# A change to a kernel

A Trainium2 kernel in Tile. Each change is traced through the code before it is run; then its result is given, and at the end why.

## The inputs

From the reference program:

~~~python
D_MODEL = 1024
BATCH = 1
SEQ = 256
DEPTH = 2
GRID_W = 64
CTX_LEN = 256
NORM_EPS = 1e-6
N_BRANCH = 3
D_BRANCH = D_MODEL
D_RNN = D_BRANCH
LRU_BLOCKS = 8
LRU_BLOCK_W = D_RNN // LRU_BLOCKS
LRU_C = 8.0
RNN_CONV = 4
D_HYENA = D_BRANCH
HYENA_ORDER = 2
HYENA_SHORT = 3
HYENA_BANDS = 16
HYENA_EMB = 2 * HYENA_BANDS + 1
HYENA_FFN = 64
HYENA_MIN_DECAY = 3.07
HYENA_MAX_DECAY = 15.35
D_SSM = D_BRANCH
SSM_HEAD_DIM = 64
SSM_HEADS = D_SSM // SSM_HEAD_DIM
SSM_GROUPS = 2
SSM_STATE = 128
SSM_CONV = 4
SSM_CHUNK = 128
D_XBC = D_SSM + 2 * SSM_GROUPS * SSM_STATE
D_FF = -(-8 * D_MODEL // (3 * 256)) * 256
IN_SIZES = (D_RNN, D_RNN, (HYENA_ORDER + 1) * D_HYENA, D_SSM, D_XBC + 2 * SSM_HEADS, N_BRANCH * D_MODEL)
D_IN = sum(IN_SIZES)
kernel_name = 'hybrid_rglru_hyena_ssd_prefix_block'
~~~

The reference program's inputs, by name, type and shape:

~~~text
x: float32 [1, 256, 1024]
c: float32 [1, 1024]
ctx: float32 [1, 256, 1024]
c_ctx: float32 [1024]
w_mod: float32 [2, 1024, 6144]
b_mod: float32 [2, 6144]
norm_mix: float32 [2, 1024]
norm_ffn: float32 [2, 1024]
w_in: float32 [2, 1024, 10784]
rnn_conv_w: float32 [2, 4, 1024]
rnn_conv_b: float32 [2, 1024]
rnn_gate_a_w: float32 [2, 2, 8, 128, 128]
rnn_gate_a_b: float32 [2, 2, 1024]
rnn_gate_x_w: float32 [2, 2, 8, 128, 128]
rnn_gate_x_b: float32 [2, 2, 1024]
rnn_lambda: float32 [2, 2, 1024]
hy_short_w: float32 [2, 3, 3072]
hy_short_b: float32 [2, 3072]
hy_w1: float32 [2, 33, 64]
hy_b1: float32 [2, 64]
hy_w2: float32 [2, 64, 64]
hy_b2: float32 [2, 64]
hy_w3: float32 [2, 64, 4096]
hy_freq: float32 [2, 64]
hy_decay: float32 [2, 4096]
hy_bias: float32 [2, 2, 1024]
ssm_conv_w: float32 [2, 4, 1536]
ssm_conv_b: float32 [2, 1536]
ssm_a_log: float32 [2, 2, 16]
ssm_dt_bias: float32 [2, 2, 16]
ssm_d: float32 [2, 16]
ssm_norm: float32 [2, 1024]
w_branch: float32 [2, 3, 1024, 1024]
w_out: float32 [2, 1024, 1024]
w_up: float32 [2, 1024, 5632]
w_down: float32 [2, 2816, 1024]
final_norm: float32 [1024]
~~~

## The kernel

This version passes the check below. Parts that the changes do not touch are left out, as marked.

~~~python
import math
from contextlib import ExitStack
import numpy as np
import concourse.bass as bass
import concourse.tile as tile
from concourse import mybir
F32 = mybir.dt.float32
F32R = mybir.dt.float32r
AF = mybir.ActivationFunctionType
ALU = mybir.AluOpType
PSUM = bass.MemoryType.PSUM
DRAM = bass.MemoryType.DRAM
P = 128
DEPTH = 2
NEG = -1.0e30
DEBUG = False
SPLIT_LAG = 4
D = 1024
KT = D // P
NTOK = 256
T = 2 * NTOK
GW = 64
GR = NTOK // GW
EPS = 1e-6
NFF = 22
FF_PARTS = ((0, 8), (8, 8), (16, 6))
LRU_C = 8.0
MT_RX, MT_RG, MT_Z, MT_P1, MT_P2, MT_SZ, MT_X, MT_B, MT_C, MT_GT, MT_DT = 0, 8, 16, 24, 32, 40, 48, 56, 58, 60, 84
NMT = 85
COLS = (
# ... lines 31 to 36 left out
COL_OFF = {}
# ... lines 38 to 41 left out
NCOL = _o
class Flow:
    def __init__(self, blk):
        self.b = blk
        self.tiles = []
        self.pos = self.ndma = self.nsplit = 0
        self.gens = []
        self.res = {}
        self.raw = {}
        self.split = {}
        self.held = set()
    def add(self, key, src, spans, n, kt=KT, need=None):
        self.tiles.append((key, src, spans, n, kt, need))
    def spawn(self, gen):
        self.gens.append([gen, 0])
        return gen
    def mark(self, key, val=True):
        self.res[key] = val
    def prefetch(self):
# ... lines 61 to 84 left out
    def gens_step(self):
        for g in list(self.gens):
# ... lines 87 to 93 left out
            while True:
# ... lines 95 to 107 left out
                if isinstance(w, int) or w not in self.res:
                    break
    def busy(self, gens):
        live = [g[0] for g in self.gens]
        return any(g in live for g in gens)
    def drain(self, gens):
        n = 0
        if DEBUG:
            print("drain", self.b.l, self.pos, [(g[0].__name__, g[1]) for g in self.gens])
        while self.busy(gens):
            self.gens_step()
            n += 1
            assert n < 1000, [g[1] for g in self.gens]
        if DEBUG:
            print('   steps', n)
# ... lines 123 to 152 left out
    def run(self, key):
        while True:
            k = self.tiles[self.pos][0]
            self.tile()
            if k == key:
                return
class Block:
    def __init__(self, tc, a, out, es):
        self.tc = tc
        self.nc = tc.nc
        self.a = a
        self.out = out
        self.es = es
        self.f = Flow(self)
        self.ring = (3, 2)
        self.l = 0
    def pool(self, name, bufs=1, space=None, es=None):
        es = es or self.es
        if space is None:
            return es.enter_context(self.tc.tile_pool(name=name, bufs=bufs))
        return es.enter_context(self.tc.tile_pool(name=name, bufs=bufs, space=space))
    @staticmethod
    def t(pool, shape, tag, dt=F32, bufs=None):
        return pool.tile(list(shape), dt, tag=tag, name=tag, bufs=bufs)
    def mm(self, out, lhsT, rhs, start=True, stop=True):
        self.nc.tensor.matmul(out=out, lhsT=lhsT, rhs=rhs, start=start, stop=stop)
    def tr(self, out, in_):
        n = in_.shape[0]
        self.nc.tensor.transpose(out, in_, self.ident[0:n, 0:n])
    def act(self, out, in_, func=AF.Identity, bias=None, scale=None):
        kw = {}
        if bias is not None:
            kw["bias"] = bias
        if scale is not None:
            kw["scale"] = scale
        self.nc.scalar.activation(out=out, in_=in_, func=func, **kw)
    def tt(self, out, in0, in1, op, eng=None):
        (eng or self.nc.vector).tensor_tensor(out=out, in0=in0, in1=in1, op=op)
    def stt(self, out, in0, scalar, in1, op0, op1):
        self.nc.vector.scalar_tensor_tensor(out=out, in0=in0, scalar=scalar, in1=in1, op0=op0, op1=op1)
    def ts(self, out, in0, s1, op0, s2=None, op1=None):
        if op1 is None:
            self.nc.vector.tensor_scalar(out=out, in0=in0, scalar1=s1, scalar2=None, op0=op0)
        else:
            self.nc.vector.tensor_scalar(out=out, in0=in0, scalar1=s1, scalar2=s2, op0=op0, op1=op1)
    def col(self, name, i=0, n=1, rows=P):
        o, w = COL_OFF[name]
        return self.pp[:rows, o + i:o + i + n]
    def pc(self):
        return self.t(self.ps_c, [P, T], "c")
    def setup(self):
        nc, a, t = self.nc, self.a, self.t
        self.cp = self.pool("cp")
        self.base = self.pool("base")
        self.ps_mm = self.pool("ps_mm", 3, PSUM)
        self.ps_a = self.pool("ps_a", 2, PSUM)
        self.ps_b = self.pool("ps_b", 1, PSUM)
        self.ps_c = self.pool("ps_c", 2, PSUM)
        self.dram = self.pool("dram", 1, DRAM)
        cp = self.cp
        cs = t(cp, [P, 2 * KT], "cs")
# ... lines 214 to 235 left out
            nc.gpsimd.dma_start(out=pp, in_=a["cols"][l])
            modt = t(cp, [P, 6, KT, 2], f"modt{l}")
            self.pps.append(pp)
            self.modts.append(modt)
    def add_in(self, mt, key, lo=0, perm=False):
        spans = [(lo, T)]
        if perm:
            spans = [(s, e) for s, e in ((lo, NTOK), (max(lo, NTOK), T)) if s < e]
        out = []
        for s, e in spans:
            cm = perm and s >= NTOK
            def pick(name, s=s, e=e, cm=cm):
                def f(k):
                    v = getattr(self, name)[:, k, s:e]
                    return v.rearrange("p (r w) -> p w r", r=GR) if cm else v
                return f
            view = (lambda o: o.rearrange("p (w r) -> p w r", r=GR)) if cm else (lambda o: o)
            out.append((s - lo, e - lo, view, pick("hhi"), pick("hlo")))
        self.f.add(key, self.a["w_in"][self.l, mt], out, T - lo)
    def add_plain(self, key, src, n, rhi, rlo, kt=KT, need=None):
        self.f.add(key, src, [(0, n, lambda o: o, rhi, rlo)], n, kt, need)
    def mod_part(self, l, q):
        ps = self.t(self.ps_b, [P, T], "b")
        sts = []
        def load(k):
            st = self.t(self.wm, [P, KT * P], "wm", bufs=self.nwm)
            self.wmq.dma_start(out=st, in_=self.a["w_mod"][l, q, k])
            sts.append(st)
        for k in range(self.nwm - 1):
            load(k)
        yield self.modstep
        for k in range(KT):
            if k + self.nwm - 1 < KT:
                load(k + self.nwm - 1)
            for j in range(4):
                self.mm(ps[32 * j:32 * j + 32, 0:256], self.silc[:, k], sts[k][:, 256 * j:256 * j + 256],
                        start=(k == 0), stop=(k == KT - 1))
            yield self.modstep
        row = self.t(self.base, [P, 256], "btmp", bufs=3)
        self.act(row, ps[:, 0:256])
        yield 2
        pt = self.t(self.ps_b, [P, T], "b")
        for h in range(2):
            self.tr(pt[:, h * P:h * P + P], row[:, h * P:h * P + P])
        o, _ = COL_OFF["b_mod"]
        bm = self.pps[l][:, o + q * KT:o + q * KT + KT]
        for h in range(2):
            src = pt[:, h * P:h * P + P].rearrange("p (j s) -> p j s", j=4)[:, :, 0:2]
            dst = self.modts[l][:, q].rearrange("p (j h) s -> p h j s", h=2)[:, h]
            b = bm.rearrange("p (j h) -> p h j", h=2)[:, h].unsqueeze(2).to_broadcast([P, 4, 2])
            self.tt(dst, src, b, ALU.add)
    def mods(self, l, qs):
        for q in qs:
            yield from self.mod_part(l, q)
    def rms_r(self, sq_sum, n, f=1.0, keep=True):
        nb = n // P
        ps = self.pc()
        for b in range(nb):
            self.mm(ps[:, b:b + 1], sq_sum[:, b * P:b * P + P], self.ones[:, 0:1])
        rc = self.t(self.base, [P, 4], "rc")
        self.act(rc[:, 0:nb], ps[:, 0:nb], AF.Sqrt, bias=self.epsc, scale=f / D)
        self.nc.vector.reciprocal(out=rc[:, 0:nb], in_=rc[:, 0:nb])
        r = self.t(self.base, [P, T], "nr")
        for b in range(nb):
            self.ts(r[:, b * P:b * P + P], self.ident, rc[:, b:b + 1], ALU.mult)
        ps = self.pc()
        self.mm(ps[:, 0:n], self.ones, r[:, 0:n])
        if not keep:
            return ps
        self.act(r[:, 0:n], ps[:, 0:n])
        return r
    def sq_acc(self, acc, k, xs):
        for s, x in enumerate(xs):
            sl = slice(s * NTOK, s * NTOK + NTOK)
            if k == 0:
                self.act(acc[:, sl], x, AF.Square)
            else:
                sq = self.t(self.base, [P, T], "btmp", bufs=3)
                self.act(sq[:, sl], x, AF.Square)
                self.tt(acc[:, sl], acc[:, sl], sq[:, sl], ALU.add)
    def g_sumsq(self, x, acc):
        yield 6
        for k in range(KT):
            self.sq_acc(acc, k, [x[0][:, k], x[1][:, k]])
            yield 1
    def g_norm(self, xs, mi, acc, qsh, wname, hi, lo):
        am = self.t(self.base, [P, KT, 2], "am")
        w = self.col(wname, 0, KT).unsqueeze(2).to_broadcast([P, KT, 2])
        self.stt(am, self.modt[:, qsh + 1], 1.0, w, ALU.add, ALU.mult)
        r = self.rms_r(acc, NTOK * len(xs), keep=False)
        for k in range(KT):
            tmp = self.t(self.base, [P, T], "btmp", bufs=3)
            for s, x in enumerate(xs):
                sl = slice(s * NTOK, s * NTOK + NTOK)
                self.stt(tmp[:, sl], x[:, k], am[:, k, mi[s]:mi[s] + 1], r[:, sl], ALU.mult, ALU.mult)
            for s, x in enumerate(xs):
                sl = slice(s * NTOK, s * NTOK + NTOK)
                sh = self.modt[:, qsh, k, mi[s]:mi[s] + 1]
                self.act(hi[:, k, sl], tmp[:, sl], AF.Identity, bias=sh)
                self.stt(lo[:, k, sl], tmp[:, sl], sh, hi[:, k, sl].bitcast(F32), ALU.add, ALU.subtract)
            yield 1
# ... lines 337 to 350 left out
    def silu2(self, out, x):
        n = x.shape[-1]
        th = self.t(self.ssd_pool, [P, T], "th")
        self.act(th[:, 0:n], x, AF.Tanh, scale=0.5)
        self.stt(out, th[:, 0:n], 1.0, x, ALU.add, ALU.mult)
    def conv(self, u, ps, w0, wstep, wname, bcol, taps):
        c = lambda k: self.col(wname, w0 + k * wstep)
        self.act(u, ps, AF.Identity, bias=bcol, scale=c(taps[0][0]))
        uv = u.rearrange("p (s n) -> p s n", n=NTOK)
        pv = ps.rearrange("p (s n) -> p s n", n=NTOK)
        for k, sh in taps[1:]:
            if sh < 0:
                o, i = uv[:, :, -sh:], pv[:, :, 0:NTOK + sh]
            else:
                o, i = uv[:, :, 0:NTOK - sh], pv[:, :, sh:]
            self.stt(o, i, c(k), o, ALU.mult, ALU.add)
    TAPS4 = ((2, 0), (1, -1), (0, -2), (3, 1))
    TAPS3 = ((1, 0), (0, -1), (2, 1))
    def ssd_start(self, last):
        nc, a, t, pl = self.nc, self.a, self.t, self.ssd_pool
        self.yc = (2, 3) if last else (0, 1, 2, 3)
        self.y0 = self.yc[0] * P
        self.ny = len(self.yc) * P
        reset = self.rt("u0", 64)
        nc.gpsimd.dma_start(out=reset, in_=a["reset"])
        self.reset = reset
        mst = self.rt("u1", cols=2 * P + 32)
        nc.gpsimd.dma_start(out=mst, in_=a["masksel"])
        maskr = t(pl, [P, 2, P], "maskr", F32R)
        sel = t(pl, [P, 32], "sel", F32R)
        nc.vector.tensor_copy(maskr.rearrange("p a b -> p (a b)"), mst[:, 0:2 * P])
        nc.vector.tensor_copy(sel, mst[:, 2 * P:2 * P + 32])
        self.maskr, self.sel = maskr, sel
        av = t(pl, [P, 64], "av")
        nc.gpsimd.dma_start(out=av, in_=a["a_log"][self.l].partition_broadcast(P))
        self.act(av, av, AF.Exp)
        self.av = av
        dsk = t(pl, [P, 16], "dsk")
        nc.gpsimd.dma_start(out=dsk, in_=a["ssm_d"][self.l].partition_broadcast(P))
        self.dsk = dsk
        nh = t(self.cp, [P, KT], "nh", bufs=2)
        self.ts(nh, self.col("ssm_norm", 0, KT), 0.5, ALU.mult)
        self.nh = nh
        self.btok = t(pl, [P, 2, 4, P], "btok")
        self.cb = t(pl, [P, 2, self.ny], "cb")
        self.yacc = t(self.base, [P, T], "nacc")
        self.ct, self.xt, self.yi, self.zs = {}, {}, {}, {}
        y = [t(self.base, [P, KT, NTOK], "yc")]
        if not last:
            y.append(t(self.base, [P, KT, NTOK], "yl"))
        self.ys = y
    def rt(self, tag, rows=P, cols=T):
        return self.t(self.rg_pool, [P, T], tag)[0:rows, 0:cols]
    def g_dt(self):
        nc, t, pl = self.nc, self.t, self.ssd_pool
        ps = yield ("dt",)
        dtc = self.rt("w0", 64)
        self.act(dtc, ps[0:64], AF.Identity, bias=self.col("dt_bias", rows=64))
        yield 1
        pt = self.pc()
        for c in range(4):
            self.tr(pt[:, c * 64:c * 64 + 64], dtc[:, c * P:c * P + P])
        w = [self.t(self.rg_pool, [P, 2, T], tag).rearrange("p d t -> p (d t)") for tag in ("r0", "i0", "r1")]
        h = [w[i // 4][:, 256 * (i % 4):256 * (i % 4) + 256] for i in range(12)]
        dtr = h[0]
        self.act(dtr, pt[:, 0:256])
        dtt = t(pl, [P, 4, 64], "dtt")
        yield 1
        self.softplus_cols(h[1:6], dtr, dtt.rearrange("p c h -> p (c h)"))
        dta = h[6].rearrange("p (c h) -> p c h", c=4)
        self.stt(dta, dtt, -1.0, self.av.unsqueeze(1).to_broadcast([P, 4, 64]), ALU.mult, ALU.mult)
        yield 4
        pt2 = self.pc()
        for c in range(4):
            self.tr(pt2[0:64, c * P:c * P + P], dta[:, c])
        acum = self.rt("w1", 64)
        nc.vector.tensor_tensor_scan(out=acum[0:32], data0=self.reset[0:32], data1=pt2[0:32], initial=0.0,
                                     op0=ALU.mult, op1=ALU.add)
        nc.vector.tensor_tensor_scan(out=acum[32:64, ::-1], data0=self.reset[32:64, ::-1], data1=pt2[32:64, ::-1],
                                     initial=0.0, op0=ALU.mult, op1=ALU.add)
        yield 1
        stk = t(pl, [P, T], "stk", F32R)
        self.act(stk[0:64], acum)
        self.tt(stk[64:128], acum, stk[0:64].bitcast(F32), ALU.subtract)
        dg = h[8][0:64].rearrange("p (c h) -> p c h", c=4)
        for c in range(4):
            self.ts(dg[0:32, c], self.ident[0:32, 0:64], acum[0:32, c * P + P - 1:c * P + P], ALU.mult)
            self.ts(dg[32:64, c], self.ident[32:64, 0:64], acum[32:64, c * P:c * P + 1], ALU.mult)
        yield 2
        pe = self.pc()
        self.mm(pe[:, 0:256], self.ones[0:64, :], dg.rearrange("p c h -> p (c h)"))
        pa = self.pc()
        for c in range(4):
            self.tr(pa[:, c * 64:c * 64 + 64], acum[:, c * P:c * P + P])
        dec = t(pl, [P, 4, 64], "dec")
        self.act(dec.rearrange("p c h -> p (c h)"), pe[:, 0:256], AF.Exp)
        aend = h[9].rearrange("p (c h) -> p c h", c=4)
        self.act(aend.rearrange("p c h -> p (c h)"), pe[:, 0:256])
        pav = pa[:, 0:256].rearrange("p (c h) -> p c h", c=4)
        ea = t(pl, [P, 4, 64], "ea")
        self.act(ea, pav, AF.Exp)
        nega = t(pl, [P, 4, 64], "nega")
        self.act(nega, pav, AF.Identity, scale=-1.0)
        yield 1
        wst = t(pl, [P, 4, 64], "wstt")
        self.tt(wst, aend, nega, ALU.add)
        self.act(wst, wst, AF.Exp)
        self.tt(wst, wst, dtt, ALU.mult)
        self.dtt, self.stk, self.dec, self.ea, self.nega, self.wst = dtt, stk, dec, ea, nega, wst
        self.f.mark(("dtok", self.l))
# ... lines 461 to 501 left out
    def g_z(self, j):
        if j > 1:
            yield ("gdone", self.l, j - 2)
        ps = yield ("Z", j)
        zs = self.t(self.ssd_pool, [P, self.ny], "zs", bufs=2)
        self.silu2(zs, ps[:, 0:self.ny])
        self.f.mark(("zok", self.l, j), zs)
# ... lines 509 to 523 left out
        def weigh(n):
            for d in range(2):
                c = order[d][n]
                x = t(pl, [P, 512], "xw", bufs=2)
                self.tt(hd(x), hd(xt[:, c]), sc(self.wst, c, d), ALU.mult, eng=nc.gpsimd)
                xw[d] = x
# ... lines 530 to 565 left out
        em, py, xd = {}, {}, {}
        def weigh(jj, d):
            x = t(pl, [P, nyc, P], "xd", bufs=3)
            h = d * 32 + 8 * g + 2 * jj
            self.tt(x.rearrange("p c (h e) -> p c h e", h=2),
                    xt[:, yc[0]:, jj * P:jj * P + P].rearrange("p c (h e) -> p c h e", h=2),
                    self.dtt[:, yc[0]:, h:h + 2].unsqueeze(3).to_broadcast([P, nyc, 2, 64]), ALU.mult,
                    eng=self.nc.gpsimd)
            xd[jj, d] = x
# ... lines 575 to 615 left out
    def gate(self, j, yt, zs):
        ys = []
        for s0 in range(0, self.ny, NTOK):
            tin, zin = yt[:, s0:s0 + NTOK], zs[:, s0:s0 + NTOK]
            y = self.ys[s0 // NTOK][:, j]
            if s0 + self.y0 >= NTOK:
                self.tt(y.rearrange("p (r w) -> p r w", r=GR), tin.rearrange("p (w r) -> p r w", r=GR),
                        zin.rearrange("p (r w) -> p r w", r=GR), ALU.mult)
            else:
                self.tt(y, tin, zin, ALU.mult)
            ys.append(y)
        self.sq_acc(self.yacc, j, ys)
        if j == KT - 1:
            self.f.mark(("yok", self.l))
    def lru_prep(self):
        t = self.t
        n = 2 * KT
        sp = t(self.cp, [P, n], "sp_lam")
        nl = t(self.cp, [P, n], "sp_nl")
        sc = t(self.cp, [P, 5, n], "sp_sc")
        self.ts(nl, self.col("rnn_lambda", 0, n), -1.0, ALU.mult)
        self.softplus_cols([sc[:, i] for i in range(5)], nl, sp)
        c8 = t(self.cp, [P, n], "c8", bufs=2)
        ch = t(self.cp, [P, n], "ch", bufs=2)
        self.ts(c8, sp, -LRU_C, ALU.mult)
        self.ts(ch, sp, LRU_C / 2, ALU.mult)
        self.c8, self.ch = c8, ch
    def g_lru(self, last, yout):
        nc, t, pl, l = self.nc, self.t, self.rg_pool, self.l
        gp = nc.gpsimd
        y0 = NTOK if last else 0
        n = T - y0
        for pr in range(KT // 2):
# ... lines 649 to 685 left out
            pgs = []
            for j in js:
                ps = yield ("rg", j)
                pgs.append(ps)
            gls = []
            for e in range(2):
                gl = t(pl, [P, n], "gl", bufs=2)
                self.act(gl, pgs[e][:, 0:n], AF.Gelu_apprx_tanh)
                gls.append(gl)
            for e in range(2):
                self.act(rr[e], rr[e], AF.Sqrt)
            yield 1
            for e, j in enumerate(js):
                r, i = rr[e], ii[e]
                for d in range(2):
                    self.stt(r[:, d], aa[e][d], 1.0, r[:, d], ALU.add, ALU.mult)
                self.tt(i, i, r, ALU.mult)
                yield 1
                h, av = r[:, 0], aa[e][0]
                nc.vector.tensor_tensor_scan(out=h, data0=av, data1=i[:, 0], initial=0.0, op0=ALU.mult, op1=ALU.add)
                h, av = r[:, 1], aa[e][1]
                for s in range(2):
                    sl = slice(s * NTOK, s * NTOK + NTOK)
                    ini = 0.0 if s == 0 else h[:, 0:1]
                    nc.vector.tensor_tensor_scan(out=h[:, sl][:, ::-1], data0=av[:, sl][:, ::-1],
                                                 data1=i[:, 1, sl][:, ::-1], initial=ini, op0=ALU.mult, op1=ALU.add)
                self.tt(r[:, 0, y0:T], r[:, 0, y0:T], r[:, 1, y0:T], ALU.add, eng=gp)
                yield 1
                self.tt(gls[e], gls[e], r[:, 0, y0:T], ALU.mult)
                gp.dma_start(out=yout[j][:, 0:n], in_=gls[e])
    def hy_start(self):
        nc, a, t, pl = self.nc, self.a, self.t, self.hy_pool
        inv = t(pl, [P, 4, P], "inv")
        nc.gpsimd.dma_start(out=inv, in_=a["inv"])
        fst = t(pl, [P, 4, P], "t1")
        nc.gpsimd.dma_start(out=fst, in_=a["fwd"])
        fhi = t(pl, [P, 4, P], "fhi", F32R)
        flo = t(pl, [P, 4, P], "flo", F32R)
        self.act(fhi, fst)
        self.tt(flo, fst, fhi.bitcast(F32), ALU.subtract)
        self.inv, self.fhi, self.flo = inv, fhi, flo
    def sin_rr(self, x, q, outs):
        big = 12582912.0
        self.ts(q, x, 1.0 / (2.0 * math.pi), ALU.mult)
        self.ts(q, q, big, ALU.add)
        self.ts(q, q, big, ALU.subtract)
        for c in (6.28125, 1.93500518798828125e-3, 3.0199159819567529e-7):
            self.stt(x, q, -c, x, ALU.mult, ALU.add)
        lim = 3.1415925
        self.ts(x, x, lim, ALU.min, -lim, ALU.max)
        for o in outs:
            self.act(o, x, AF.Sin)
    def g_filters(self, l, fp, sets):
        nc, a, t = self.nc, self.a, self.t
        col = lambda name: self.pps[l][:64, COL_OFF[name][0]:COL_OFF[name][0] + 1]
        emb = t(fp, [33, NTOK], "emb")
        self.wmq.dma_start(out=emb, in_=a["emb"])
        w1 = t(fp, [33, 64], "w1")
        self.wmq.dma_start(out=w1, in_=a["hy_w1"][l])
        w2 = t(fp, [64, 64], "w2")
        self.wmq.dma_start(out=w2, in_=a["hy_w2"][l])
        kbas = t(fp, [P, 5, P], "kbas")
        nc.gpsimd.dma_start(out=kbas, in_=a["kbas"])
        h2 = t(fp, [P, 2, NTOK], "h2")
        fr = col("hy_freq")
        x, q, h1 = (sets[0][0][i][0:64, 0:NTOK] for i in range(3))
        ps = self.pc()
        self.mm(ps[0:64, 0:NTOK], w1, emb)
        self.ts(x, ps[0:64, 0:NTOK], col("hy_b1"), ALU.add, fr, ALU.mult)
        yield 2
        self.sin_rr(x, q, [h1])
        yield 2
        ps = self.pc()
        self.mm(ps[0:64, 0:NTOK], w2, h1)
        self.ts(x, ps[0:64, 0:NTOK], col("hy_b2"), ALU.add, fr, ALU.mult)
        nc.vector.memset(h2, 0.0)
        yield 2
        self.sin_rr(x, q, [h2[0:64, 0], h2[64:128, 1]])
        yield 2
        def work(i):
            for jp in range(i, KT // 2, len(sets)):
                if i:
                    yield 1
                yield from self.filt(l, jp, fp, kbas, h2, *sets[i])
        self.fgens = [self.f.spawn(work(i)) for i in range(len(sets))]
    def slots(self):
        w = [self.t(self.base, [P, KT, T], tag) for tag in ("hhi", "hlo")]
        return [w[i // KT][:, i % KT] for i in range(11)], w[1][:, 3:KT], self.ps_c, "c"
    def filt(self, l, jp, fp, kbas, h2, sl, ks, pool, ptag):
        nc, t = self.nc, self.t
        gp = nc.gpsimd
        pc = lambda: t(pool, [P, T], ptag)
        hv = {(ti, d): sl[2 * ti + d] for ti in range(2) for d in range(2)}
        acc, s0, dcs = sl[4], sl[5], sl[6:8]
        dcy, w3 = sl[8:10], sl[10]
        q = self.wmq
# ... lines 782 to 785 left out
        for n, (d, ti) in enumerate(((0, 0), (0, 1), (1, 0), (1, 1))):
# ... lines 787 to 791 left out
            if ti == 0:
                self.stt(h, ps, self.maska, dc, ALU.mult, ALU.mult)
            else:
                self.tt(h, ps, dc, ALU.mult)
            yield 1
            if n == 0:
                self.act(acc, h, AF.Abs)
            else:
                self.act(dc, h, AF.Abs)
                self.tt(acc, acc, dc, ALU.add)
        a0, a1, b0, b1 = hv[0, 0], hv[0, 1], hv[1, 0], hv[1, 1]
        s1, d0, d1 = dcs[0], dcs[1], b0
# ... lines 804 to 809 left out
        for b in range(4):
            self.mm(pt[:, b:b + 1], acc[:, b * P:b * P + P], self.ones[:, 0:1])
            self.mm(pt[:, 4 + b:5 + b], w3[:, b * P:b * P + P], h2[:, 0, 0:1])
        kc = self.kcol[l][:, jp]
        inv, cb, k0 = kc[:, 0:4], kc[:, 4:8], kc[:, 8:12]
        self.act(k0, pt[:, 4:8])
        self.act(inv, pt[:, 4:8], AF.Abs)
        self.tt(inv, inv, pt[:, 0:4], ALU.add)
        nc.vector.reciprocal(out=inv, in_=inv)
        self.tt(cb, inv, k0, ALU.mult)
        o, _ = COL_OFF["hy_bias"]
        hb = self.pps[l][:, o:o + 2 * KT].rearrange("p (o j) -> p o j", o=2)[:, :, 2 * jp:2 * jp + 2]
# ... lines 822 to 828 left out
        for n, src in enumerate((sp, sm, sp, dm, dp)):
# ... lines 830 to 832 left out
            yield 1
        q.dma_start(out=self.kd[l, jp], in_=ks)
    def load_ks(self, jp, o):
        k = self.t(self.hy_pool, [P, 5, 256], f"ks{o}", bufs=2)
        self.nc.gpsimd.dma_start(out=k, in_=self.kd[self.l, jp][:, :, o * 256:o * 256 + 256])
        self.ks[jp, o] = k
    def g_part(self, u, n, js, w):
        t, pl = self.t, self.hy_pool
# ... lines 841 to 843 left out
        for e, j in enumerate(js):
            ps = yield ("hy", n, j)
            if m is None:
                m = t(pl, [P, 2, NTOK], f"hp{n}", bufs=2)
            ci = n * KT + j
            self.conv(m.rearrange("p s n -> p (s n)")[:, e * w:e * w + w], ps[:, 0:w], ci, 3 * KT, "hy_short_w",
                      self.col("hy_short_b", ci), self.TAPS3)
        self.f.mark(("part", self.l, u, n), m)
    def g_unit(self, u, js, un, jp, yout, last):
        nc, t, pl = self.nc, self.t, self.hy_pool
        rev = slice(NTOK - 1, P - 1, -1)
        w = NTOK if last else T
        for n in range(3):
            self.f.spawn(self.g_part(u, n, js, w))
        if u:
            yield ("udone", self.l, u - 1)
        z = yield ("part", self.l, u, 0)
        spans = [(slice(0, 2), un)] if not last else [(slice(0, 1), 0), (slice(1, 2), 1)]
        for o in range(2):
            sd = t(pl, [P, 2, 2, P], "sd")
# ... lines 864 to 876 left out
            for f, grp, b, src in ((fc, 0, 0, 0), (fc, 1, 1, 1), (fs, 0, 2, 1), (fs, 1, 3, 0)):
                self.mm(f[:, grp], self.fhi[:, b], th[:, src], start=True, stop=False)
                self.mm(f[:, grp], self.fhi[:, b], tl[:, src], start=False, stop=False)
                self.mm(f[:, grp], self.flo[:, b], th[:, src], start=False, stop=True)
            ks = self.ks[jp, o]
            def kv(sl):
                if last:
                    return ks[:, sl]
                return ks[:, sl, un * P:un * P + P].unsqueeze(2).to_broadcast([P, 2, 2, P])
            def fv(f):
                return f if last else f.rearrange("p g (s c) -> p g s c", s=2)
            kr, kq, ki = kv(slice(0, 2)), kv(slice(2, 0, -1)), kv(slice(3, 5))
            pp = t(pl, [P, 2, 256], "pp")
# ... lines 890 to 898 left out
            self.tt(qq, qq, t2, ALU.subtract)
            if (last or un == 1) and jp + 2 < KT // 2:
                self.load_ks(jp + 2, o)
            p = yield ("part", self.l, u, o + 1)
            yield 2
            uv = t(self.ps_b, [P, 2, 2, P], "b")
            for s in range(2):
                c = slice(s * P, s * P + P)
                self.mm(uv[:, 0, s], pp[:, 0, c], self.inv[:, 0], start=True, stop=False)
                self.mm(uv[:, 0, s], qq[:, 1, c], self.inv[:, 3], start=False, stop=True)
                self.mm(uv[:, 1, s], pp[:, 1, c], self.inv[:, 1], start=True, stop=False)
                self.mm(uv[:, 1, s], qq[:, 0, c], self.inv[:, 2], start=False, stop=True)
            inv, cb = self.kcol[self.l][:, jp, 0:4], self.kcol[self.l][:, jp, 4:8]
            vs = t(pl, [P, 2, P], "vs")
            g = t(pl, [P, 2, NTOK], "t1")
            for sp, ti in spans:
                iv, cv = inv[:, o * 2 + ti:o * 2 + ti + 1], cb[:, o * 2 + ti:o * 2 + ti + 1]
                self.act(vs[:, sp], uv[:, 1, sp], AF.Identity, scale=iv)
                self.stt(g[:, sp, 0:P], z[:, sp, 0:P], cv, vs[:, sp], ALU.mult, ALU.add)
                self.stt(g[:, sp, rev], z[:, sp, rev], cv, vs[:, sp], ALU.mult, ALU.subtract)
                self.stt(g[:, sp, 0:P], uv[:, 0, sp], iv, g[:, sp, 0:P], ALU.mult, ALU.add)
                self.stt(g[:, sp, rev], uv[:, 0, sp], iv, g[:, sp, rev], ALU.mult, ALU.add)
            self.tt(p, p, g, ALU.mult)
            z = p
        self.f.mark(("udone", self.l, u))
        if last:
            for e, j in enumerate(js):
                nc.gpsimd.dma_start(out=yout[j][:, 0:NTOK], in_=z[:, e])
        else:
            nc.gpsimd.dma_start(out=yout[js[0]], in_=z.rearrange("p s n -> p (s n)"))
    def g_split(self, b, yd, n):
        t = self.t
        shi = t(self.sp_pool, [P, KT, n], "shi", F32R)
        slo = t(self.sp_pool, [P, KT, n], "slo", F32R)
        self.sb[b] = (shi, slo)
        if b == 2:
            yield ("yok", self.l)
            yield SPLIT_LAG
            r = self.rms_r(self.yacc, n, 0.25)
            yield 1
            for j in range(KT):
                for s in range(n // NTOK):
                    sl = slice(s * NTOK, s * NTOK + NTOK)
                    y = self.ys[s][:, j]
                    self.stt(y, y, self.nh[:, j:j + 1], r[:, sl], ALU.mult, ALU.mult)
                    self.act(shi[:, j, sl], y)
                    self.tt(slo[:, j, sl], y, shi[:, j, sl].bitcast(F32), ALU.subtract)
                yield 1
            self.m = [t(self.base, [P, KT, NTOK], "yc")]
            if n > NTOK:
                self.m.append(t(self.base, [P, KT, NTOK], "yl"))
        else:
            ys = []
            def load(j):
                y = t(self.v_pool, [P, T], "yld", bufs=3)[:, 0:n]
                self.nc.gpsimd.dma_start(out=y, in_=yd[j][:, 0:n])
                ys.append(y)
            for j in range(3):
                load(j)
            yield ("splitgo", self.l, b)
            for j in range(KT):
                self.act(shi[:, j], ys[j])
                self.tt(slo[:, j], ys[j], shi[:, j].bitcast(F32), ALU.subtract)
                if j + 3 < KT:
                    load(j + 3)
                if j % 2:
                    yield 1
        self.f.mark(("split", self.l, b))
    def g_branch(self, b, n):
        t = self.t
        gs = {}
        def gates():
            for j in range(KT):
                ps = yield ("gt", b, j)
                gs[j] = t(self.base, [P, T], "btmp", bufs=3)[:, 0:n]
                self.act(gs[j], ps[:, 0:n], AF.Tanh, scale=0.5)
        self.gate_gen = self.f.spawn(gates())
        for j in range(KT):
            ps = yield ("wb", b, j)
            g = gs[j]
            if b == 2:
                for s, m in enumerate(self.m):
                    sl = slice(s * NTOK, s * NTOK + NTOK)
                    self.stt(m[:, j], g[:, sl], 1.0, ps[:, sl], ALU.add, ALU.mult)
            else:
                self.stt(g[:, 0:n], g[:, 0:n], 1.0, ps[:, 0:n], ALU.add, ALU.mult)
                for s, m in enumerate(self.m):
                    sl = slice(s * NTOK, s * NTOK + NTOK)
                    self.tt(m[:, j], m[:, j], g[:, sl], ALU.add)
            if b == 1:
                self.split_m(j)
    def split_m(self, j):
        a = self.t(self.v_pool, [P, T], "vh", F32R, bufs=11)
        b = self.t(self.v_pool, [P, T], "vl", F32R, bufs=11)
        for s, m in enumerate(self.m):
            sl = slice(s * NTOK, s * NTOK + NTOK)
            self.act(a[:, sl], m[:, j], scale=0.5)
            self.stt(b[:, sl], m[:, j], 0.5, a[:, sl].bitcast(F32), ALU.mult, ALU.subtract)
        self.mh.append(a)
        self.ml.append(b)
    def g_out(self, xprev, xnew, mi, acc):
        for j in range(KT):
            xp = xprev(j)
            ps = yield ("wo", j)
            for s, x in enumerate(xnew):
                sl = slice(s * NTOK, s * NTOK + NTOK)
                self.stt(x[:, j], ps[:, sl], self.modt[:, 2, j, mi[s]:mi[s] + 1], xp[s], ALU.mult, ALU.add)
            self.sq_acc(acc, j, [x[:, j] for x in xnew])
    def g_up(self, n):
        t = self.t
        for f in range(NFF):
            pg = yield ("ug", f)
            sg = t(self.base, [P, T], "btmp", bufs=3)
            self.act(sg[:, 0:n], pg[:, 0:n], AF.Silu)
            pu = yield ("uu", f)
            self.tt(sg[:, 0:n], pu[:, 0:n], sg[:, 0:n], ALU.mult)
            a = t(self.v_pool, [P, T], "vh", F32R, bufs=11)
            b = t(self.v_pool, [P, T], "vl", F32R, bufs=11)
            self.act(a[:, 0:n], sg[:, 0:n])
            self.tt(b[:, 0:n], sg[:, 0:n], a[:, 0:n].bitcast(F32), ALU.subtract)
            self.vh[f], self.vl[f] = a, b
    def g_down(self, x, mi, acc):
        for i, (k0, nk) in enumerate(FF_PARTS):
            for j in range(KT):
                ps = yield ("dn", i, j)
                for s, xx in enumerate(x):
                    sl = slice(s * NTOK, s * NTOK + NTOK)
                    self.stt(xx[:, j], ps[:, sl], self.modt[:, 5, j, mi[s]:mi[s] + 1], xx[:, j], ALU.mult, ALU.add)
                if i == len(FF_PARTS) - 1:
                    self.sq_acc(acc, j, [xx[:, j] for xx in x])
    def plan(self, last):
        f, a, l = self.f, self.a, self.l
        y0 = NTOK if last else 0
        n = T - y0
        X = lambda j: self.add_in(MT_X + j, ("X", j), perm=True)
        Z = lambda j: self.add_in(MT_SZ + j, ("Z", j), lo=y0)
        H = lambda i, j: self.add_in(MT_Z + 8 * i + j, ("hy", i, j), lo=y0)
        RX = lambda j: self.add_in(MT_RX + j, ("rx", j))
        RG = lambda j: self.add_in(MT_RG + j, ("rg", j), lo=y0)
        GT = lambda b, j: self.add_in(MT_GT + b * KT + j, ("gt", b, j), lo=y0)
        WB = lambda b, j: self.add_plain(("wb", b, j), a["w_branch"][l, b, j], n, lambda k: self.sb[b][0][:, k],
                                         lambda k: self.sb[b][1][:, k], need=("split", l, b))
        self.add_in(MT_DT, ("dt",), perm=True)
        for g in range(2):
# ... lines 1043 to 1053 left out
        def s_branch(j):
            WB(2, j)
            if j + 2 < KT:
                GT(2, j + 2)
        if last:
            for u in range(4):
                for i in range(3):
                    H(i, 2 * u), H(i, 2 * u + 1)
                s_branch(2 * u), s_branch(2 * u + 1)
        else:
            H(0, 0), H(1, 0), H(2, 0)
            for j in range(1, KT):
# ... lines 1066 to 1075 left out
        def up(i):
            for w, s in ((0, "ug"), (1, "uu")):
                self.add_plain((s, i), a["w_up"][l, w, i], n, lambda k: self.fhi2[:, k, 0:n], lambda k: self.flo2[:, k, 0:n])
# ... lines 1079 to 1086 left out
    def run(self):
        nc, t, f = self.nc, self.t, self.f
        self.setup()
        x = [t(self.base, [P, KT, NTOK], "yc"), t(self.base, [P, KT, NTOK], "yl")]
        yr = [t(self.dram, [P, T], f"yr{j}") for j in range(KT)]
        yh = [t(self.dram, [P, T], f"yh{j}") for j in range(KT)]
        self.kd = {(l, jp): t(self.dram, [P, 5, T], f"kd{l}{jp}") for l in range(DEPTH) for jp in range(KT // 2)}
        self.kcol = [t(self.cp, [P, KT // 2, 12], f"kcol{l}") for l in range(DEPTH)]
        acc = t(self.base, [P, T], "nacc")
        for l in range(DEPTH):
            self.l = l
            last = l == DEPTH - 1
            self.pp, self.modt = self.pps[l], self.modts[l]
            f.res.clear()
            self.plan(last)
            y0 = NTOK if last else 0
            n = T - y0
            mi = (1,) if last else (0, 1)
            with ExitStack() as ls:
                self.ring = (3, 3) if last else (3, 2)
                self.wp = self.pool(f"wp{l}", es=ls)
                st = ExitStack()
                if l == 0:
                    self.wm = self.pool("wm0", es=st)
                    self.nwm, self.wmq, self.modstep = 9, nc.sync, 2
                    fp = self.pool("fl0", es=st)
                    sets = []
                    for i in range(2):
                        w = t(fp, [P, 2 * KT, T], f"w{i}")
                        sets.append(([w[:, k] for k in range(11)], w[:, 11:]) + ((self.ps_a, "a"), (self.ps_c, "c"))[i])
                    f.spawn(self.g_filters(0, fp, sets))
                    f.gens_step()
                    g = f.spawn(self.mods(0, (1, 0)))
                    f.gens_step()
                    for s in range(2):
                        nc.sync.dma_start(out=x[s], in_=self.a["x"][s])
                    sq = f.spawn(self.g_sumsq(x, acc))
                    f.drain([g, sq])
                f.prefetch()
                hhi = t(self.base, [P, KT, T], "hhi", F32R)
                hlo = t(self.base, [P, KT, T], "hlo", F32R)
                self.hhi, self.hlo = hhi, hlo
                f.spawn(self.g_norm(x, (0, 1), acc, 0, "norm_mix", hhi, hlo))
                f.drain([g[0] for g in f.gens])
                f.drain(self.fgens)
                st.close()
                self.sb, self.mh, self.ml, self.vh, self.vl = {}, [], [], {}, {}
                with self.tc.tile_pool(name=f"rg{l}", bufs=1) as self.rg_pool, \
                        self.tc.tile_pool(name=f"ssd{l}", bufs=1) as self.ssd_pool:
                    self.ssd_start(last)
                    self.lru_prep()
                    f.spawn(self.g_dt())
                    for g in range(2):
                        f.spawn(self.g_bc(g))
                    for j in range(KT):
                        f.spawn(self.g_x(j))
                    for j in range(KT):
                        f.spawn(self.g_z(j))
                    for g in range(2):
                        f.spawn(self.g_states(g))
                        f.spawn(self.g_heads(g))
                    f.spawn(self.g_lru(last, yr))
                    br = f.spawn(self.g_branch(2, n))
                    f.run(("gt", 2, 1))
                    f.drain([g[0] for g in f.gens if g[0] not in (br, self.gate_gen)])
                self.sp_pool = self.pool(f"sp{l}", es=ls)
                with self.tc.tile_pool(name=f"hy{l}", bufs=1) as self.hy_pool:
                    f.spawn(self.g_split(2, None, n))
                    self.hy_start()
                    self.ks = {}
                    for i in range(4):
                        self.load_ks(i // 2, i % 2)
                    units = [[2 * u, 2 * u + 1] for u in range(4)] if last else [[j] for j in range(KT)]
                    for u, js in enumerate(units):
                        f.spawn(self.g_unit(u, js, 0 if last else js[0] % 2, js[0] // 2, yh, last))
                    f.run(("wb", 2, 7))
                    f.drain([g[0] for g in f.gens])
                self.v_pool = self.pool(f"v{l}", es=ls)
                self.wm = self.v_pool
                self.nwm, self.wmq, self.modstep = 3, nc.gpsimd, 2
                md = None
                if not last:
                    md = f.spawn(self.mods(0, (2, 3, 4, 5)))
                for b, yd in ((0, yr), (1, yh)):
                    f.spawn(self.g_split(b, yd, n))
                    f.mark(("splitgo", l, b))
                    f.spawn(self.g_branch(b, n))
                    f.run(("wb", b, 7))
                f.drain([g[0] for g in f.gens if g[0] is not md])
                def xprev(j):
                    if last:
                        return [x[1][:, j]]
                    b = t(self.v_pool, [P, T], "yld", bufs=3)
                    for s in range(2):
                        nc.gpsimd.dma_start(out=b[:, s * NTOK:s * NTOK + NTOK], in_=self.a["x"][s, :, j])
                    return [b[:, 0:NTOK], b[:, NTOK:T]]
                if last:
                    xn = [x[1]]
                else:
                    xn = [t(self.base, [P, KT, NTOK], "yc"), t(self.base, [P, KT, NTOK], "yl")]
                acc = t(self.base, [P, T], "nacc")
                f.spawn(self.g_out(xprev, xn, mi, acc))
                f.run(("wo", 7))
                f.drain([g[0] for g in f.gens])
                h2h = t(self.sp_pool, [P, KT, n], "shi", F32R)
                h2l = t(self.sp_pool, [P, KT, n], "slo", F32R)
                self.fhi2, self.flo2 = h2h, h2l
                g = f.spawn(self.g_norm(xn, mi, acc, 3, "norm_ffn", h2h, h2l))
                if not last:
                    f.spawn(self.g_filters(1, self.pool("fl1", es=ls), [self.slots()]))
                f.drain([g])
                acc = t(self.base, [P, T], "nacc")
                f.spawn(self.g_up(n))
                f.spawn(self.g_down(xn, mi, acc))
                if not last:
                    f.spawn(self.mods(1, (1, 0, 2, 3, 4, 5)))
                f.run(("dn", 2, 7))
                f.drain([g[0] for g in f.gens])
            x = xn
        r = self.rms_r(acc, NTOK)
        fn = t(self.cp, [P, KT], "fn")
        nc.sync.dma_start(out=fn, in_=self.a["final_norm"])
        for k in range(KT):
            o = t(self.base, [P, T], "btmp", bufs=3)
            self.stt(o[:, 0:NTOK], x[0][:, k], fn[:, k:k + 1], r[:, 0:NTOK], ALU.mult, ALU.mult)
            nc.sync.dma_start(out=self.out[k], in_=o[:, 0:NTOK])
def build(tc, a, out):
    with ExitStack() as es:
        es.enter_context(tc.manual_schedule(engines={mybir.EngineType.PE, mybir.EngineType.Activation}))
        Block(tc, a, out, es).run()
def _consts():
    i = np.arange(P)
    f = np.float64
    tt = i[:, None].astype(f) + 0.5
    ev, od = (2 * i)[None].astype(f), (2 * i + 1)[None].astype(f)
    w = 2 * np.pi / 512
    ce, co = np.cos(w * tt * ev), np.cos(w * tt * od)
    se, so = np.sin(w * tt * ev), np.sin(w * tt * od)
    se[:, 0] = (-1.0) ** i
    fwd = np.stack([ce, co, se, so], 1)
    we = np.full((P, 1), 2.0)
    we[0] = 1.0
    inv = np.stack([ce.T * we, co.T * 2, se.T * we, so.T * 2], 1) / 512
    p = i[:, None].astype(f)
    kce, kco = np.cos(w * p * ev), np.cos(w * p * od)
# ... lines 1232 to 1262 left out
    reset[32:64, P - 1::P] = 0.0
    return {"ident": np.eye(P, dtype=f4), "fwd": fwd.astype(f4), "inv": inv.astype(f4), "kbas": kbas.astype(f4),
            "emb": np.ascontiguousarray(emb[tok].T), "misc": misc, "masksel": masksel, "reset": reset}
def layout(inp):
    g = {k: np.asarray(v) for k, v in inp.items()}
    def chan(v):
        v = v.reshape(-1, v.shape[-1] // P, P)
        return v.reshape(-1, P).T
    def tiles(w):
        k, m = w.shape
        return np.ascontiguousarray(w.reshape(k // P, P, m // P, P).transpose(2, 1, 0, 3))
    def row_col(v):
        c = np.zeros((P, 1), np.float32)
        c[:v.shape[0], 0] = v
        return c
    a = _consts()
    a["x"] = np.ascontiguousarray(np.stack([g["ctx"][0], g["x"][0]]).reshape(2, NTOK, KT, P).transpose(0, 3, 2, 1))
# ... lines 1280 to 1284 left out
    dt[:, :, 32:48] = wi[:, :, 7696:7712]
    a["w_in"] = np.stack([np.concatenate([tiles(wi[l][:, :7680]), tiles(wi[l][:, 7712:]), tiles(dt[l])]) for l in range(DEPTH)])
    a["gate_w"] = np.ascontiguousarray(
        np.stack([g["rnn_gate_a_w"], g["rnn_gate_x_w"]], 1).reshape(DEPTH, 4, KT, P, P).transpose(0, 2, 3, 1, 4))
    a["w_branch"] = np.stack([np.stack([tiles(g["w_branch"][l, b]) for b in range(3)]) for l in range(DEPTH)])
    a["w_out"] = np.stack([tiles(g["w_out"][l]) for l in range(DEPTH)])
    a["w_up"] = np.stack([tiles(g["w_up"][l]).reshape(2, NFF, P, KT, P) for l in range(DEPTH)])
    a["w_down"] = np.stack([tiles(g["w_down"][l]) for l in range(DEPTH)])
    a["hy_w1"] = g["hy_w1"]
    a["hy_w2"] = g["hy_w2"]
# ... lines 1295 to 1322 left out
def kernel(**inputs):
    import concourse.bacc as _bacc
    from concourse.bass_utils import run_bass_kernel_spmd as _run
    arrays = layout(inputs)
    nc = _bacc.Bacc("TRN2", target_bir_lowering=False, num_devices=1)
    a = {k: nc.dram_tensor(f"in_{k}", v.shape, F32, kind="ExternalInput").ap() for k, v in arrays.items()}
    out = nc.dram_tensor("out", (KT, P, NTOK), F32, kind="ExternalOutput").ap()
    with tile.TileContext(nc) as tc:
        build(tc, a, out)
    r = _run(nc, [{f"in_{k}": v for k, v in arrays.items()}], core_ids=[0])
    o = r.results[0]["out"]
    return np.ascontiguousarray(o.reshape(D, NTOK).T).reshape(1, NTOK, D)
~~~

## The check

Each version is built for the chip and then run in the instruction-level simulator with its race detector on. The run must end, and the outputs must be finite and agree with the reference within bounds. A version can fail by a data race, a semaphore race, a deadlock, NaN or inf, wrong values, a read of memory that it has not written, or a refusal by the build. The simulator fills memory that was never written with NaN and refuses most reads of bytes that still belong to an earlier tile. Tile gives a tile its slot at its first write; tiles of one tag take their slots in the order in which the code first writes them, while other ready work may be reordered; a deadlock over slots is found when the kernel is built.

## Change 1, to the kernel above

~~~diff
--- before.py
+++ after.py
@@ -263,7 +263,7 @@
             sts.append(st)
         for k in range(self.nwm - 1):
             load(k)
-        yield self.modstep
+        yield 2 * self.modstep
         for k in range(KT):
             if k + self.nwm - 1 < KT:
                 load(k + self.nwm - 1)
@@ -713,7 +713,7 @@
                 yield 1
                 self.tt(gls[e], gls[e], r[:, 0, y0:T], ALU.mult)
                 gp.dma_start(out=yout[j][:, 0:n], in_=gls[e])
-    def hy_start(self):
+    def g_hy_start(self):
         nc, a, t, pl = self.nc, self.a, self.t, self.hy_pool
         inv = t(pl, [P, 4, P], "inv")
         nc.gpsimd.dma_start(out=inv, in_=a["inv"])
@@ -721,9 +721,13 @@
         nc.gpsimd.dma_start(out=fst, in_=a["fwd"])
         fhi = t(pl, [P, 4, P], "fhi", F32R)
         flo = t(pl, [P, 4, P], "flo", F32R)
+        self.inv, self.fhi, self.flo = inv, fhi, flo
+        self.ks = {}
+        for i in range(4):
+            self.load_ks(i // 2, i % 2)
+        yield 5
         self.act(fhi, fst)
         self.tt(flo, fst, fhi.bitcast(F32), ALU.subtract)
-        self.inv, self.fhi, self.flo = inv, fhi, flo
     def sin_rr(self, x, q, outs):
         big = 12582912.0
         self.ts(q, x, 1.0 / (2.0 * math.pi), ALU.mult)
@@ -928,10 +932,12 @@
             nc.gpsimd.dma_start(out=yout[js[0]], in_=z.rearrange("p s n -> p (s n)"))
     def g_split(self, b, yd, n):
         t = self.t
-        shi = t(self.sp_pool, [P, KT, n], "shi", F32R)
-        slo = t(self.sp_pool, [P, KT, n], "slo", F32R)
-        self.sb[b] = (shi, slo)
+        def tiles():
+            bufs = 1 if n > NTOK else 2
+            self.sb[b] = tuple(t(self.sp_pool, [P, KT, n], tag, F32R, bufs=bufs) for tag in ("shi", "slo"))
+            return self.sb[b]
         if b == 2:
+            shi, slo = tiles()
             yield ("yok", self.l)
             yield SPLIT_LAG
             r = self.rms_r(self.yacc, n, 0.25)
@@ -950,12 +956,14 @@
         else:
             ys = []
             def load(j):
-                y = t(self.v_pool, [P, T], "yld", bufs=3)[:, 0:n]
+                y = t(self.sp_pool, [P, n], "yld", bufs=3)
                 self.nc.gpsimd.dma_start(out=y, in_=yd[j][:, 0:n])
                 ys.append(y)
             for j in range(3):
                 load(j)
             yield ("splitgo", self.l, b)
+            yield 10 if n <= NTOK and not b else 1
+            shi, slo = tiles()
             for j in range(KT):
                 self.act(shi[:, j], ys[j])
                 self.tt(slo[:, j], ys[j], shi[:, j].bitcast(F32), ALU.subtract)
@@ -1131,8 +1139,8 @@
                 f.drain(self.fgens)
                 st.close()
                 self.sb, self.mh, self.ml, self.vh, self.vl = {}, [], [], {}, {}
-                with self.tc.tile_pool(name=f"rg{l}", bufs=1) as self.rg_pool, \
-                        self.tc.tile_pool(name=f"ssd{l}", bufs=1) as self.ssd_pool:
+                with self.tc.tile_pool(name=f"ssd{l}", bufs=1) as self.ssd_pool, \
+                        self.tc.tile_pool(name=f"rg{l}", bufs=1) as self.rg_pool:
                     self.ssd_start(last)
                     self.lru_prep()
                     f.spawn(self.g_dt())
@@ -1152,31 +1160,36 @@
                 self.sp_pool = self.pool(f"sp{l}", es=ls)
                 with self.tc.tile_pool(name=f"hy{l}", bufs=1) as self.hy_pool:
                     f.spawn(self.g_split(2, None, n))
-                    self.hy_start()
-                    self.ks = {}
-                    for i in range(4):
-                        self.load_ks(i // 2, i % 2)
+                    f.spawn(self.g_hy_start())
+                    sr = f.spawn(self.g_split(0, yr, n))
                     units = [[2 * u, 2 * u + 1] for u in range(4)] if last else [[j] for j in range(KT)]
                     for u, js in enumerate(units):
                         f.spawn(self.g_unit(u, js, 0 if last else js[0] % 2, js[0] // 2, yh, last))
+                    if last:
+                        f.mark(("splitgo", l, 0))
                     f.run(("wb", 2, 7))
-                    f.drain([g[0] for g in f.gens])
+                    f.drain([g[0] for g in f.gens if g[0] is not sr])
                 self.v_pool = self.pool(f"v{l}", es=ls)
                 self.wm = self.v_pool
                 self.nwm, self.wmq, self.modstep = 3, nc.gpsimd, 2
                 md = None
                 if not last:
                     md = f.spawn(self.mods(0, (2, 3, 4, 5)))
-                for b, yd in ((0, yr), (1, yh)):
-                    f.spawn(self.g_split(b, yd, n))
-                    f.mark(("splitgo", l, b))
+                if not last:
+                    f.mark(("splitgo", l, 0))
+                else:
+                    f.mark(("splitgo", l, 1))
+                f.spawn(self.g_split(1, yh, n))
+                for b in range(2):
                     f.spawn(self.g_branch(b, n))
                     f.run(("wb", b, 7))
+                    if not last and b == 0:
+                        f.mark(("splitgo", l, 1))
                 f.drain([g[0] for g in f.gens if g[0] is not md])
                 def xprev(j):
                     if last:
                         return [x[1][:, j]]
-                    b = t(self.v_pool, [P, T], "yld", bufs=3)
+                    b = t(self.sp_pool, [P, n], "yld", bufs=3)
                     for s in range(2):
                         nc.gpsimd.dma_start(out=b[:, s * NTOK:s * NTOK + NTOK], in_=self.a["x"][s, :, j])
                     return [b[:, 0:NTOK], b[:, NTOK:T]]
@@ -1185,15 +1198,16 @@
                 else:
                     xn = [t(self.base, [P, KT, NTOK], "yc"), t(self.base, [P, KT, NTOK], "yl")]
                 acc = t(self.base, [P, T], "nacc")
-                f.spawn(self.g_out(xprev, xn, mi, acc))
+                go = f.spawn(self.g_out(xprev, xn, mi, acc))
+                if not last:
+                    f.spawn(self.g_filters(1, self.pool("fl1", es=ls), [self.slots()]))
                 f.run(("wo", 7))
-                f.drain([g[0] for g in f.gens])
-                h2h = t(self.sp_pool, [P, KT, n], "shi", F32R)
-                h2l = t(self.sp_pool, [P, KT, n], "slo", F32R)
+                f.drain([go])
+                bufs = 1 if n > NTOK else 2
+                h2h = t(self.sp_pool, [P, KT, n], "shi", F32R, bufs=bufs)
+                h2l = t(self.sp_pool, [P, KT, n], "slo", F32R, bufs=bufs)
                 self.fhi2, self.flo2 = h2h, h2l
                 g = f.spawn(self.g_norm(xn, mi, acc, 3, "norm_ffn", h2h, h2l))
-                if not last:
-                    f.spawn(self.g_filters(1, self.pool("fl1", es=ls), [self.slots()]))
                 f.drain([g])
                 acc = t(self.base, [P, T], "nacc")
                 f.spawn(self.g_up(n))
~~~

### Trace

1. The hunks, in order.
   - `mod_part`: the first yield becomes `2 * self.modstep`.
   - `hy_start` becomes generator `g_hy_start`: the DMAs, tiles and four `load_ks` come first, then `yield 5`, then the writes of `fhi` and `flo`.
   - `g_split`: `shi`/`slo` get `bufs` 1 (n=512) or 2 (n=256). For b 0 and 1 they are created after `splitgo` and one more yield. Tag `yld` moves from `v_pool` to `sp_pool`, shape `[P, n]`, 3 slots.
   - The `rg` and `ssd` pools swap nesting.
   - `run`: `g_split(0)` is spawned inside the `hy` block and left out of its drain. `g_split(1)` is spawned before the branch loop. The `splitgo` marks move.
   - `xprev`: `yld` comes from `sp_pool`.
   - `g_out` is drained alone, `g_filters(1)` is spawned beside it, and `h2h`/`h2l` take `bufs`.

2. `mod_part`: the first trip emits `nwm - 1` loads, then yields 4 instead of 2. No tile or index changes, and `load(k + self.nwm - 1)` keeps its order. This closes.

3. `g_hy_start`: could `fhi` be read before it is written? `g_unit` reads `self.fhi[:, b]` in its forward matmuls after `("part", l, u, 0)` and after left-out lines 864 to 876. The write is emitted five steps after the generator starts. The units need a `("hy", 0, 0)` tile and the left-out code in between, and that yield count is not printed. The names `self.inv`, `self.fhi` and `self.ks` are set before the yield, so no name is missing. The order of emission stays open and is not assumed to be a fault. `fst` shares tag `t1` with `g`. `g` is written after the inverse matmuls, which come after matmuls reading `fhi`, so this does not tighten the question.

4. Pool swap: both pools open and close in the same `with`, and no tile outlives it. `yr` is in DRAM. This closes.

5. Space: `yld` is 3 slots of 512 × 4 = 2048 bytes, 6 KiB per partition in layer 0, now present beside `hy0`, while `v0` loses the same. In layer 1, `shi` with 2 slots is 2 × 8 × 256 × 4 = 16 KiB, and `slo` the same, against 8 KiB each before, plus 3 KiB of `yld`. The total beside `hy` cannot be formed from the printed lines.

6. `yr` reads move earlier: `g_split(0)` loads `yd[j]`, while `g_lru` writes `yout[j]` by `gp.dma_start`. `g_lru` is drained before `sp_pool` opens, so the writes precede the reads in code, and Tile orders accesses to the DRAM tile. This closes.

7. `yh` reads: `g_split(1)` is spawned after the `hy` drain. Every `g_unit` is outside the exception `g[0] is not sr`, so all writers of `yh` have been emitted. This closes.

8. Tag `shi`, layer 0, one slot: `sb[2]` is followed by `sb[0]`, whose `tiles()` runs after `splitgo` 0, marked after `f.run(("wb", 2, 7))`. Every matmul reading `sb[2]` is emitted by then. `sb[1]` follows mark 1, set after `("wb", 0, 7)`. That order is sound for this tag.

9. Tag `yld`, layer 0 (`last` False, n = 512), is the next question: in what order do the two splits, now alive together, write its 3 slots? In the `hy` block `sr` runs `for j in range(3): load(j)`, giving A0, A1, A2 in slots 0, 1, 2. It then stops at `yield ("splitgo", self.l, b)`. The mark in that block is under `if last`, so `sr` is still stopped when the block ends.

10. After the block, `f.mark(("splitgo", l, 0))` sets the key, `f.spawn(self.g_split(1, yh, n))` appends the second split, and `f.run(("wb", 0, 7))` begins stepping. `gens_step` is partly left out. Its printed end breaks out of a generator's loop when `isinstance(w, int) or w not in self.res`. `sr` resumes first, reaches `yield 10 if n <= NTOK and not b else 1`, which gives 1 for n = 512, and breaks. It has emitted no read of A0 and no `load(3)`.

11. In the same pass the list reaches the new split, whose counter is spawned as 0. Its loads stand before its first yield: B0, B1, B2 are emitted. It then stops at `("splitgo", 0, 1)`, which is marked only after `f.run(("wb", 0, 7))`. Code order for `yld` is now A0 A1 A2 B0 B1 B2.

12. Next pass: `sr` makes `shi`, `slo`; at j = 0 it reads A0 and calls `load(3)`, so A3 comes seventh. At j = 1 it reads A1 and emits A4. Middle trip: j = 3 reads A3 and emits A6. Last trip: j = 7 reads A7.

13. Slots: B0, B1 and B2 can take slots 0, 1 and 2 as A0, A1 and A2 are released. Tiles of one tag are first written in code order, so A3 needs a slot after B2. All three then belong to B0 to B2, and A3 needs the release of B0.

14. Who releases B0? Only `self.act(shi[:, j], ys[j])` and the following `tt` in split 1, at j = 0. That activation is emitted after mark 1, hence after `("wb", 0, 7)`. Activation is under `manual_schedule`, so it follows the activation of A3, which waits for A3's DMA. Its destination also needs the single `shi` slot of `sb[0]`, whose readers are the `("wb", 0, j)` matmuls over all eight k, among them k = 3 made from A3.

15. The cycle is therefore: A3's load waits for B0's release; B0's release waits for split 1's first activation; that waits for A3's activation and for `sb[0]`; both wait for A3's load. Could `sr` finish its loads first? They need passes j 0–1, 2–3 and 4, three passes after its yield of 1, while split 1 issues its loads at its first pass. The old code spawned split 1 only after `("wb", 0, 7)`, so this order did not arise there.

16. Layer 1: mark 0 is set inside the `hy` block, `sr` counts 10 and proceeds while the `wb` 2 tiles run, so its eight loads likely precede split 1. The fault does not depend on that layer.

17. `xprev` and the filters: `xprev`'s `yld` shape `[P, n]` with n = 512 matches `b[:, NTOK:T]`. `g_filters(1)` writes slots in `hhi`/`hlo` after the last `gt` tiles were emitted. `drain([go])` covers `acc`, which the norm reads. These close.

18. Weighing: the `fhi` emission order and the space total remain open on unseen lines. The `yld` cycle in layer 0 follows from printed yields, three slots and the in-order rule of a tag, on every schedule. A slot deadlock is found when the kernel is built, ahead of any value. The forecast is a deadlock at `load(3)` of the first split.

Verdict before the run: it deadlocks (chance of passing: 7 in 100).

### Result

The version deadlocked.

~~~text
DeadlockException: Deadlock detected!
Tile hlo_7212 (needed by I-7378, InstDMACopy from kernel.py::786) is waiting for a slot of tag 'hlo' (without tag= or offset=, a tile's tag is its name) of pool 'base' (bufs=1); all of that tag's slots are held by hlo_608.
Tile wst_5863 (needed by I-5864, InstDMACopy from kernel.py::82) is waiting for a slot of tag 'wst' (without tag= or offset=, a tile's tag is its name) of pool 'wp0' (bufs=3); all of that tag's slots are held by wst_5654, wst_5711, wst_5803.
Tile yld_5829 (needed by I-5830, InstDMACopy from kernel.py::960) is waiting for a slot of tag 'yld' (without tag= or offset=, a tile's tag is its name) of pool 'sp0' (bufs=3); all of that tag's slots are held by yld_5811, yld_5813, yld_5815.
Tile wm_5971 (needed by I-5972, InstDMACopy from kernel.py::262) is waiting for a slot of tag 'wm' (without tag= or offset=, a tile's tag is its name) of pool 'v0' (bufs=3); all of that tag's slots are held by wm_5886, wm_5915, wm_5939.
If the tiles on a line above must be live at the same time, raise bufs= for their tag or give some of them another tag.
  line 1344, in kernel: with tile.TileContext(nc) as tc:
~~~

## Trying a fix

Steps 9 to 15 found this fault. `yld_5829` of `sp0`, needed by `I-5830` at `kernel.py::960`, is A3; `yld_5811`, `yld_5813` and `yld_5815` are B0 to B2, `bufs=3`. The `hlo`, `wst` and `wm` lines are likely work held up behind it. Split 1 must issue its loads after split 0's last.

~~~diff
--- before.py
+++ after.py
@@ -1180,7 +1180,9 @@
                 else:
                     f.mark(("splitgo", l, 1))
-                f.spawn(self.g_split(1, yh, n))
                 for b in range(2):
                     f.spawn(self.g_branch(b, n))
+                    if b == 0:
+                        f.run(("wb", 0, 0))
+                        f.spawn(self.g_split(1, yh, n))
                     f.run(("wb", b, 7))
                     if not last and b == 0:
~~~

Tile `("wb", 0, 0)` needs `("split", l, 0)`, marked after A7's reads, so `yld` is written A0 to A7, then B0 to B2, in both layers. The early loads of split 1 remain. Open risks are step 3's order of `fhi`, step 5's space total, and `drain([go])`, which no longer waits for `md` before the norm reads `modt`. The message's `wm` numbers suggest several steps per tile, so `md` likely ends in time. Chance of passing: 77 in 100.

The patched version passed the check.

The pass confirms that the order of the `yld` first writes was the fault; the patched version was not run on a chip. The patch cures it and keeps part of the early start: split 1's loads now begin after `("wb", 0, 0)`, in layer 1 too, where no fault was shown. A tag of its own for split 1's loads would also break this cycle, if its extra slots fit; that was not tried. How `need` holds a tile, and the steps per tile read from the `wm` numbers, were guesses at left-out lines.

## Why change 1 failed

The deciding rule, that tiles of one tag are first written in the order in which the code writes them, is a stated rule of Tile; the three slots come from `bufs=3`. Before the change `g_split(1)` was spawned only after `f.run(("wb", 0, 7))`, when split 0 had emitted all its loads and reads, so no load of split 0 could queue behind a tile of split 1.

On a chip. The build stops while the instructions are being ordered, so no program exists and nothing reaches a chip.

The trace in hindsight. The forecast was right, and by the real cause. Steps 9 to 15 decided it, and they hold. Steps 10 and 11 rested on the partly unseen `gens_step`, for list order and stepping; the result agrees with them.

The patched version keeps the early `g_split(0)`, the late `fhi` write and the two-slot `shi`/`slo`, so the doubts of steps 3 and 5, `fhi` order and space beside `hy`, are settled by its pass as far as the check goes. Step 16's remark on layer 1 was not tested, since the failing version was never run and the patch moves split 1's loads there as well. Step 17 looked at `drain([go])` only for `acc`; that `md` is left out of that drain was raised in the try's forecast, and the check found no fault there.

To carry over. When two generators that share one tile tag are made to overlap, write out the order of the tag's first writes across both, and check that no first write needs a slot whose release waits, directly or through the other generator, for that same write.
